# A change to a kernel

A Trainium2 kernel in raw Bass for eight cores. Each change is traced through the code before it is run; then its result is given, and at the end why.

## The reference

~~~python
import math
import jax, jax.numpy as jnp
from jax import lax
import numpy as np
D_MODEL = 2048
BATCH = 1
SEQ = 16384
DEPTH = 1
DEC_BATCH = 4
DEC_SEQ = 2048
PAST_LEN = 128
ATTN_WIDTH = D_MODEL // 2
HEAD_DIM = 64
N_HEADS = ATTN_WIDTH // HEAD_DIM
POOL_WIDTH = D_MODEL - ATTN_WIDTH
POOL_WINDOWS = (2, 4, 8, 16)
N_POOL_GROUPS = len(POOL_WINDOWS)
POOL_GROUP = POOL_WIDTH // N_POOL_GROUPS
DILATED_PATTERNS = ((128, 1), (512, 4), (2048, 16))
D_FF = 4 * D_MODEL
IN_WIDTH = 3 * ATTN_WIDTH + POOL_WIDTH
EPS = 1e-6
NEG = -1e30
kernel_name = "hybrid_dilated_attn_multiscale_pool_encoder"
def _rmsnorm(x, g):
    xf = x.astype(jnp.float32)
    y = xf * lax.rsqrt(jnp.mean(xf * xf, axis=-1, keepdims=True) + EPS)
    return (y * g.astype(jnp.float32)).astype(x.dtype)
def _alibi_slopes(n_heads):
    return jnp.asarray([2.0 ** (-8.0 * (h + 1) / n_heads) for h in range(n_heads)], dtype=jnp.float32)
def _block_size(L, r):
    bs = 1
    while bs * 2 <= r and L % (bs * 2) == 0:
        bs *= 2
    return bs
def _dilated_branch(q, k, v, slopes, window, dilation):
    B, T, H, Dh = q.shape
    d = dilation
    r = window // (2 * d)
    L = T // d
    bs = _block_size(L, r)
    nb = -(-r // bs)
    nblk = L // bs
    Kw = (2 * nb + 1) * bs
    pad = nb * bs
    def split(a):
        return a.reshape(B, L, d, H, Dh).transpose(0, 2, 3, 1, 4)
    qb = split(q).astype(jnp.float32).reshape(B, d, H, nblk, bs, Dh)
    kp = jnp.pad(split(k), ((0, 0), (0, 0), (0, 0), (pad, pad), (0, 0)))
    vp = jnp.pad(split(v), ((0, 0), (0, 0), (0, 0), (pad, pad), (0, 0)))
    idx = jnp.arange(nblk)[:, None] * bs + jnp.arange(Kw)[None, :]
    kw = kp[:, :, :, idx, :].astype(jnp.float32)
    vw = vp[:, :, :, idx, :].astype(jnp.float32)
    s = jnp.einsum('bchnqe,bchnke->bchnqk', qb, kw)
    qpos = jnp.arange(nblk)[:, None] * bs + jnp.arange(bs)[None, :]
    kpos = idx - pad
    dist = jnp.abs(qpos[:, :, None] - kpos[:, None, :])
    valid = (dist <= r) & (kpos[:, None, :] >= 0) & (kpos[:, None, :] < L)
    bias = -slopes[:, None, None, None] * (dist * d).astype(jnp.float32)[None]
    s = jnp.where(valid[None, None, None], s + bias[None, None], NEG)
    m = jnp.max(s, axis=-1, keepdims=True)
    p = jnp.exp(s - m)
    den = jnp.sum(p, axis=-1, keepdims=True)
    o = jnp.einsum('bchnqk,bchnke->bchnqe', p, vw) / den
    lse = (m + jnp.log(den))[..., 0]
    o = o.reshape(B, d, H, L, Dh).transpose(0, 3, 1, 2, 4).reshape(B, T, H, Dh)
    lse = lse.reshape(B, d, H, L).transpose(0, 3, 1, 2).reshape(B, T, H)
    return o, lse
def _dilated_attention(q, k, v):
    slopes = _alibi_slopes(q.shape[2])
    outs, lses = [], []
    for window, dil in DILATED_PATTERNS:
        o, lse = _dilated_branch(q, k, v, slopes, window, dil)
        outs.append(o)
        lses.append(lse)
    w = jax.nn.softmax(jnp.stack(lses, axis=0), axis=0)
    out = jnp.sum(w[..., None] * jnp.stack(outs, axis=0), axis=0)
    return out.astype(q.dtype)
def _multiscale_pool(u, pool_w, pool_scale):
    B, T, C = u.shape
    uf = u.astype(jnp.float32)
    cs = jnp.concatenate([jnp.zeros((B, 1, C), jnp.float32), jnp.cumsum(uf, axis=1)], axis=1)
    ug = uf.reshape(B, T, N_POOL_GROUPS, POOL_GROUP)
    csg = cs.reshape(B, T + 1, N_POOL_GROUPS, POOL_GROUP)
    t = jnp.arange(T)
    outs = []
    for g, w in enumerate(POOL_WINDOWS):
        lo = jnp.clip(t - w // 2, 0, T)
        hi = jnp.clip(t + w // 2, 0, T)
        ssum = csg[:, hi, g, :] - csg[:, lo, g, :]
        cnt = (hi - lo).astype(jnp.float32)[None, :, None]
        outs.append(ssum / cnt - ug[:, :, g, :])
    pooled = jnp.stack(outs, axis=2)
    y = jnp.einsum('btgc,gcd->btgd', pooled, pool_w.astype(jnp.float32)).reshape(B, T, C)
    return (y * pool_scale.astype(jnp.float32)).astype(u.dtype)
def _layer(x, ln1_g, w_in, pool_w, pool_scale, w_out, ln2_g, w1, w2):
    B, T, _ = x.shape
    h = _rmsnorm(x, ln1_g)
    proj = h @ w_in
    q = proj[..., :ATTN_WIDTH].reshape(B, T, N_HEADS, HEAD_DIM) * (HEAD_DIM ** -0.5)
    k = proj[..., ATTN_WIDTH:2 * ATTN_WIDTH].reshape(B, T, N_HEADS, HEAD_DIM)
    v = proj[..., 2 * ATTN_WIDTH:3 * ATTN_WIDTH].reshape(B, T, N_HEADS, HEAD_DIM)
    u = proj[..., 3 * ATTN_WIDTH:]
    attn = _dilated_attention(q, k, v).reshape(B, T, ATTN_WIDTH)
    pool = _multiscale_pool(u, pool_w, pool_scale)
    x = x + jnp.concatenate([attn, pool], axis=-1) @ w_out
    h = _rmsnorm(x, ln2_g)
    x = x + jnp.square(jax.nn.relu(h @ w1)) @ w2
    return x
def _trunk(x, ln1_g, w_in, pool_w, pool_scale, w_out, ln2_g, w1, w2, final_g):
    for l in range(DEPTH):
        x = _layer(x, ln1_g[l], w_in[l], pool_w[l], pool_scale[l], w_out[l], ln2_g[l], w1[l], w2[l])
    return _rmsnorm(x, final_g)
def setup_inputs(seed: int = 0) -> dict:
    key = jax.random.key(seed)
    ks = jax.random.split(key, 11)
    f32 = jnp.float32
    x_prompt = jax.random.normal(ks[0], (BATCH, SEQ, D_MODEL), f32)
    x_sample = jax.random.normal(ks[1], (DEC_BATCH, DEC_SEQ, D_MODEL), f32)
    ln1_g = 1.0 + 0.02 * jax.random.normal(ks[2], (DEPTH, D_MODEL), f32)
    w_in = jax.random.normal(ks[3], (DEPTH, D_MODEL, IN_WIDTH), f32) * D_MODEL ** -0.5
    pool_w = jax.random.normal(ks[4], (DEPTH, N_POOL_GROUPS, POOL_GROUP, POOL_GROUP), f32) * POOL_GROUP ** -0.5
    pool_scale = 1.0 + 0.1 * jax.random.normal(ks[5], (DEPTH, POOL_WIDTH), f32)
    w_out = jax.random.normal(ks[6], (DEPTH, D_MODEL, D_MODEL), f32) * D_MODEL ** -0.5
    ln2_g = 1.0 + 0.02 * jax.random.normal(ks[7], (DEPTH, D_MODEL), f32)
    w1 = jax.random.normal(ks[8], (DEPTH, D_MODEL, D_FF), f32) * D_MODEL ** -0.5
    w2 = jax.random.normal(ks[9], (DEPTH, D_FF, D_MODEL), f32) * D_FF ** -0.5
    final_g = 1.0 + 0.02 * jax.random.normal(ks[10], (D_MODEL,), f32)
    return {"x_prompt": x_prompt, "x_sample": x_sample, "ln1_g": ln1_g, "w_in": w_in,
            "pool_w": pool_w, "pool_scale": pool_scale, "w_out": w_out, "ln2_g": ln2_g,
            "w1": w1, "w2": w2, "final_g": final_g}
def reference(x_prompt, x_sample, ln1_g, w_in, pool_w, pool_scale, w_out, ln2_g, w1, w2, final_g):
    y_prompt = _trunk(x_prompt, ln1_g, w_in, pool_w, pool_scale, w_out, ln2_g, w1, w2, final_g)
    y_sample = _trunk(x_sample, ln1_g, w_in, pool_w, pool_scale, w_out, ln2_g, w1, w2, final_g)
    return (y_prompt, y_sample)
~~~

## The kernel

This version passes the check below. Parts that the changes do not touch are left out, as marked.

~~~python
import contextlib
import numpy as np
import concourse.bass as bass
import concourse.mybir as mybir
from concourse.bass_utils import run_bass_kernel_spmd
F32 = mybir.dt.float32
BF16 = mybir.dt.bfloat16
U8 = mybir.dt.uint8
AF = mybir.ActivationFunctionType
ALU = mybir.AluOpType
D = 2048
DFF = 8192
EPS = 1e-6
NCORES = 8
NROW = 5120
NOWN = 3072
VW = 1536
ENGS = ("pe", "act", "dve", "pool", "sp")
EPOCH = 16000
KB = 1024
FAR = 60000.0
class Op:
    __slots__ = ("eng", "fn", "dma", "waits", "marked", "sem", "val", "semkey", "seq", "clk",
                 "idx", "prio", "burst", "need", "users", "missing", "ready", "start", "end")
    def __init__(self, eng, fn, dma, semkey):
        self.eng, self.fn, self.dma, self.semkey = eng, fn, dma, semkey
        self.waits = []
        self.marked = False
        self.sem = None
        self.val = 0
        self.seq = 0
        self.clk = None
        self.need = set()
        self.users = []
def free_size(ap):
    n = 1
    for _, k in list(ap.ap)[1:]:
        n *= k
    return n
class Cost:
    def __init__(self, eng):
        self.eng = eng
        self.ns = 0.0
        self.land = 0.0
    def _vec(self, out, ins):
        n = free_size(out)
        if self.eng == "pool":
            self.ns = 100.0 + 2.25 * n
            return
        psum = any(x.tensor.name == "ps" for x in ins)
        half = all(_DTSIZE[x.dtype] == 2 for x in [out, *ins]) and not psum
        dims = max(len(list(x.ap)) for x in [out, *ins])
        per = 0.53 if half and dims < 5 else (1.7 if dims > 3 and psum else 1.06)
        self.ns = 150.0 + per * n
    def matmul(self, out, lhsT, rhs, start, stop, skip_group_check):
        n = free_size(rhs)
        self.ns = max(64.0, n / 2.4 + 3.0) * (4.2 if _DTSIZE[rhs.dtype] == 4 else 1.0)
    def activation(self, out, in_, func, scale=1.0):
        self.ns = 190.0 + 0.83 * free_size(out) + (0.0 if isinstance(scale, float) else 90.0)
    def tensor_tensor(self, out, in0, in1, op):
        self._vec(out, [in0, in1])
    def scalar_tensor_tensor(self, out, in0, scalar, in1, op0, op1):
        self._vec(out, [in0, in1])
    def tensor_scalar(self, out, in0, scalar1, scalar2, op0, op1=None):
        self._vec(out, [in0])
    def tensor_copy(self, out, in_):
        self._vec(out, [in_])
    def tensor_reduce(self, out, in_, op, axis):
        self._vec(in_, [in_])
    def memset(self, ap, value):
        self.ns = 150.0 + free_size(ap)
    def dma_start(self, out, in_):
        n = 1
        for _, k in list(in_.ap):
            n *= k
        run = list(out.ap)[-1][1] * _DTSIZE[out.dtype]
        self.land = n * max(_DTSIZE[in_.dtype], _DTSIZE[out.dtype]) / 300.0 * (1.4 if run < 512 else 1.0)
        self.ns = 700.0 if self.eng == "pool" else 400.0
class Sched:
    MARGIN = {"pe": 230.0, "act": 160.0, "dve": 150.0, "pool": 150.0}
    def __init__(self, nc):
        self.nc = nc
        self.ops = []
        self.last_w = {}
        self.readers = {}
        self.range = {}
        self.alias = None
        self.last_dma = {}
        self.urgent = False
        self.burst = None
    def reg(self, key, off, nbytes, p0=0, p1=128):
        assert self.alias is None and key not in self.range, key
        self.range[key] = (off, off + nbytes, p0, p1)
    def freeze(self):
        self.alias = {}
        items = list(self.range.items())
        for k, (a, b, p, q) in items:
            self.alias[k] = tuple(k2 for k2, (a2, b2, p2, q2) in items
                                  if k2 != k and a < b2 and a2 < b and p < q2 and p2 < q)
    def op(self, eng, fn, reads=(), writes=(), dma=False, semkey=None):
# ... lines 101 to 121 left out
        for r in reads:
            self.readers.setdefault(r, []).append(o)
        for r in writes:
            self.last_w[r] = o
            self.readers[r] = []
        self.ops.append(o)
        return o
    def pe(self, fn, reads=(), writes=()):
        return self.op("pe", fn, reads, writes)
    def act(self, fn, reads=(), writes=()):
        return self.op("act", fn, reads, writes)
    def dve(self, fn, reads=(), writes=()):
        return self.op("dve", fn, reads, writes)
    def evict(self, eng, fn, reads, writes):
        o = self.op(eng, fn, reads, writes)
        o.prio = (0, o.idx)
    def pool(self, fn, reads=(), writes=()):
        return self.op("pool", fn, reads, writes)
    def dma(self, eng, out, in_, reads=(), writes=(), semkey=None):
        if semkey is None:
            semkey = writes[0]
        return self.op(eng, lambda e: e.dma_start(out=out, in_=in_), reads, writes,
                       dma=True, semkey=semkey)
    def plan(self):
        cost = {e: Cost(e) for e in ENGS}
        for o in self.ops:
            o.missing = len(o.need)
            o.ready = 0.0
            for d in o.need:
                d.users.append(o)
        open_ = {e: [] for e in ENGS}
        for o in self.ops:
            if o.missing == 0:
                open_[o.eng].append(o)
        free = {e: 0.0 for e in ENGS}
        wire = 0.0
# ... lines 158 to 161 left out
        while True:
# ... lines 163 to 186 left out
            stale.add(e)
            order.append(o)
            for u in o.users:
                if u.eng == e and not o.dma:
# ... lines 191 to 199 left out
                if u.missing == 0:
                    open_[u.eng].append(u)
                    stale.add(u.eng)
        assert len(order) == len(self.ops)
        self.ops = order
    def place_waits(self):
        count = {}
        known_of = {e: {} for e in ENGS}
        for o in self.ops:
            eng = o.eng
            clockkey = ("dma", o.semkey) if o.dma else eng
            count[clockkey] = o.seq = count.get(clockkey, 0) + 1
            known = known_of[eng]
            best = {}
            for d in o.need:
                if d.eng == "pe" and eng == "pe" and not d.dma:
                    continue
                dk = ("dma", d.semkey) if d.dma else d.eng
                if known.get(dk, 0) < d.seq and (dk not in best or best[dk].seq < d.seq):
                    best[dk] = d
            keep = [(dk, d) for dk, d in best.items()
                    if not any(d2 is not d and d2.clk.get(dk, 0) >= d.seq for d2 in best.values())]
            for dk, d in keep:
                d.marked = True
                o.waits.append(d)
                for k, v in d.clk.items():
                    if known.get(k, 0) < v:
                        known[k] = v
                if known.get(dk, 0) < d.seq:
                    known[dk] = d.seq
            o.clk = dict(known)
            o.clk[clockkey] = max(o.clk.get(clockkey, 0), o.seq)
    def emit(self):
        nc = self.nc
# ... lines 234 to 237 left out
        def get_sem(key):
            if key not in sems:
                sems[key] = stack.enter_context(nc.semaphore("s%d" % len(sems)))
            return sems[key]
# ... lines 242 to 255 left out
        for o in self.ops:
            per[o.eng].append(o)
        def run(name, eng):
            for o in per[name]:
                for d in o.waits:
                    eng.wait_ge(d.sem, d.val)
                ins = o.fn(eng)
                if o.marked:
                    ins.then_inc(o.sem, 16 if o.dma else 1)
            if name == "sp":
                for o in final.values():
                    eng.wait_ge(o.sem, o.val)
        with nc.Block() as block:
            @block.tensor
            def _(e):
                run("pe", e)
            @block.scalar
            def _(e):
                run("act", e)
            @block.vector
            def _(e):
                run("dve", e)
            @block.gpsimd
            def _(e):
                run("pool", e)
            @block.sync
            def _(e):
                run("sp", e)
        stack.close()
_DTSIZE = {F32: 4, BF16: 2}
def class_of(r):
    return 4 * (r % 4) + r // 4
def build_program():
    nc = bass.Bass("TRN2", target_bir_lowering=False)
    def din(name, shape, dt=F32):
        return nc.dram_tensor(name, list(shape), dt, kind="ExternalInput").ap()
    xT = din("xT", [10 * 128, 16 * 512]).rearrange("(b p) (k t) -> b p k t", p=128, t=512)
    xh_d = din("xh", [128, 16 * 48])
    wk_d = din("wk", [8 * 128, 2048])
    wq_d = din("wq", [8 * 128, 2048])
    wu_d = din("wu", [8 * 128, 2048])
    wv_d = din("wv", [2 * 128, 16 * 512])
    wo_d = din("wo", [16 * 128, 2048])
    w1_d = din("w1", [64 * 128, 2048])
    w2_d = din("w2", [64 * 128, 2048])
    pw_d = din("pw", [128, 4 * 2 * 256])
    cols_d = din("cols", [128, 64])
    base_d = din("base", [3 * 128, 1216])
    er_d = din("er", [128, 3 * 4 * 16])
    yT = nc.dram_tensor("yT", [3 * 128, 16 * 1024], F32, kind="ExternalOutput").ap()
    yT = yT.rearrange("(u p) (m t) -> u p m t", p=128, t=1024)
    def scratch(name, shape, dt):
        return nc.dram_tensor(name, list(shape), dt).ap()
    KT = scratch("KT", [1024, NROW], BF16)
    VA = scratch("VA", [NROW, VW], BF16)
    QT = scratch("QT", [3 * 1024, 1024], BF16)
    HT = scratch("HT", [3 * 128, 16 * 1024], BF16).rearrange("(u p) (k t) -> u p k t", p=128, t=1024)
    AO = scratch("AO", [3 * 128, 8 * 1024], BF16).rearrange("(u p) (k t) -> u p k t", p=128, t=1024)
    R1 = scratch("R1", [128, NOWN], F32)
    S = Sched(nc)
    stack = contextlib.ExitStack()
    ARENA = 203 * KB
    arena = stack.enter_context(nc.sbuf_tensor("arena", [128, ARENA], U8))
    ones = stack.enter_context(nc.sbuf_tensor("ones", [128, 128], F32))
    cols = stack.enter_context(nc.sbuf_tensor("cols_sb", [128, 64], F32))
    er = stack.enter_context(nc.sbuf_tensor("er_sb", [128, 3 * 4 * 16], F32))
    hTh = stack.enter_context(nc.sbuf_tensor("hTh", [128, 16 * 48], BF16))
    uh = stack.enter_context(nc.sbuf_tensor("uh", [128, 8 * 48], F32))
    rsh = stack.enter_context(nc.sbuf_tensor("rsh", [128, 48], F32))
    rcol = [stack.enter_context(nc.sbuf_tensor("rcol%d" % i, [128, 4], F32)) for i in range(2)]
    ps = stack.enter_context(nc.psum_tensor("ps", [128, 4096], F32))
    g1c, g2c, gfc, psc = cols[:, 0:16], cols[:, 16:32], cols[:, 32:48], cols[:, 48:56]
    def tile(key, off, shape, dt, p0=0, p1=128):
        n = _DTSIZE[dt]
        for s in shape:
            n *= s
        assert off % 4 == 0 and off + n <= ARENA, (key, off, n)
        if key is not None:
            S.reg(key, off, n, p0, p1)
        a = arena[:, off:off + n].bitcast(dt)
        if len(shape) == 2:
            a = a.rearrange("p (a b) -> p a b", b=shape[1])
        elif len(shape) == 3:
            a = a.rearrange("p (a b c) -> p a b c", b=shape[1], c=shape[2])
        return a
    def bank(b):
        return ps[:, 512 * b:512 * b + 512]
    bank_rr = [0]
    bank_set = [list(range(8))]
    def next_bank():
        bank_rr[0] += 1
        return bank_set[0][bank_rr[0] % len(bank_set[0])]
    wk = [tile(("wk", m), 4 * KB * m, [16, 128], BF16) for m in range(8)]
    wv = []
    for n in range(2):
        for h in range(2):
            S.reg(("wv", n, h), 32 * KB + 16 * KB * n + 8 * KB * h, 8 * KB)
        wv.append(tile(None, 32 * KB + 16 * KB * n, [16, 512], BF16))
    wq = [tile(("wq", m), 64 * KB + 4 * KB * m, [16, 128], BF16) for m in range(8)]
    hT = []
    for i in range(2):
        for k in range(16):
            S.reg(("hT", i, k), 96 * KB + 16 * KB * i + KB * k, KB)
        hT.append(tile(None, 96 * KB + 16 * KB * i, [16, 512], BF16))
    NXS = 3
    xs = [tile(("xs", i), 128 * KB + 8 * KB * i, [4, 512], F32) for i in range(NXS)]
    sq = [tile(("sq", i), 152 * KB + 4 * KB * i, [1024], F32) for i in range(2)]
    acc = tile("acc", 160 * KB, [1024], F32)
    acc2 = acc[:, 0:512]
    rsB = [tile(("rsB", i), 166 * KB + 2 * KB * i, [512], F32) for i in range(2)]
    stk = [tile(("stk", i), 170 * KB + 4 * KB * i, [4, 512], BF16) for i in range(2)]
    stq = []
    for m in range(8):
        S.reg(("stq", m), 178 * KB + 2 * KB * m, 2 * KB)
    stq = tile(None, 178 * KB, [8, 1024], BF16)
    stv = [tile(("stv", i), 194 * KB + 3 * KB * i, [8, 192], BF16) for i in range(2)]
    xhs = tile("xhs", 200 * KB, [16, 48], F32)
    x0q = tile("x0q", 178 * KB, [4, 512], F32)
    xk = tile(None, 0, [16, 1024], BF16)
    h2 = xk
    for k in range(16):
        S.reg(("xk", k), 2 * KB * k, 2 * KB)
    yq = []
    for q in range(4):
        off = 32 * KB + 16 * KB * q
        for k in range(4):
            for j in range(4):
                S.reg(("y", 4 * q + k, j), off + 4 * KB * k + KB * j, KB)
        yq.append(tile(None, off, [4, 1024], F32))
    def y_ap(m, t0, n):
        return yq[m // 4][:, m % 4, t0:t0 + n]
    def y_res(m, t0, n):
        return [("y", m, j) for j in range(t0 // 256, (t0 + n) // 256)]
    NWR = 8
    wr = [tile(("wr", i), 96 * KB + 4 * KB * i, [16, 128], BF16) for i in range(NWR)]
    NW1, NW2 = 4, 6
    w1r = [tile(("w1r", i), 96 * KB + 4 * KB * i, [16, 128], BF16) for i in range(NW1)]
    w2r = [tile(("w2r", i), ((112 + 4 * i) if i < 4 else (144 + 4 * (i - 4))) * KB, [2048], BF16)
           for i in range(NW2)]
    w2x = [tile(("w2r", 6 + i), (168 + 4 * i) * KB, [2048], BF16) for i in range(2)]
    def w2_slot(n):
        l = n % 64
        i = l % NW2 if l < 60 else (6, 7, 0, 1)[l - 60]
        return i, (w2r + w2x)[i]
    at = tile(None, 128 * KB, [8, 1024], BF16)
    po = []
    for k in range(8):
        S.reg(("at", k), (128 + 2 * k) * KB, 2 * KB)
        po.append(tile(("po", k), ((144 + 2 * k) if k < 4 else (190 + 2 * (k - 4))) * KB, [1024], BF16))
    aT = []
    for i in range(2):
        for f in range(4):
            for h in range(2):
                S.reg(("aT", i, f, h), 128 * KB + 8 * KB * i + 2 * KB * f + KB * h, KB)
        aT.append(tile(None, 128 * KB + 8 * KB * i, [4, 1024], BF16))
    rl = [tile(("rl", i), 152 * KB + 2 * KB * i, [512], F32) for i in range(2)]
    frs = tile(None, 152 * KB, [1024], F32)
    r2b = tile(None, 156 * KB, [1024], F32)
    for h in range(2):
        S.reg(("r2b", h), 156 * KB + 2 * KB * h, 2 * KB)
    fsq = [tile(("fsq", i), 160 * KB + 2 * KB * i, [512], F32) for i in range(2)]
    facc = tile(None, 164 * KB, [1024], F32)
    for j in range(4):
        S.reg(("facc", j), 164 * KB + KB * j, KB)
        S.reg(("frs", j), 152 * KB + KB * j, KB)
    NXR = 3
    xr = []
    for i in range(NXR):
        for h in range(2):
            S.reg(("xr", i, h), (160 + 4 * i + 2 * h) * KB, 2 * KB)
        xr.append(tile(None, (160 + 4 * i) * KB, [1024], F32))
    osq = [tile(("osq", i), (172 + 4 * i) * KB, [1024], F32) for i in range(2)]
    oacc = tile("oacc", 180 * KB, [1024], F32)
    pw = tile("pw", 199 * KB, [4, 2, 256], BF16)
    UTW = 1040
    pools = []
    for tag, o in ((0, 32 * KB), (1, 160 * KB)):
        b_ = {"tag": tag}
        b_["ut"] = [tile(("ut", tag, i), o + 4160 * i, [UTW], F32) for i in range(2)]; o += 8320
        b_["sa"] = tile(("sa", tag), o, [UTW], F32); o += 4160
        b_["sb"] = tile(("sb", tag), o, [UTW], F32); o += 4160
        b_["pooled"] = []
        for i in range(2):
            for k in range(2):
                S.reg(("pooled", tag, i, k), o + 2 * KB * k, 2 * KB)
            b_["pooled"].append(tile(None, o, [2, 1024], BF16)); o += 4 * KB
        b_["r1b"] = tile(("r1b", tag), o, [1024], F32); o += 4 * KB
        assert o <= (64 if tag == 0 else 190) * KB, o
        pools.append(b_)
    def att_bufs(tag, place, nq, npt):
        b_ = {"tag": tag, "n": 0}
        def many(name, n, shape, dt, size):
            return [tile((name, tag, i), place[name] + size * i, shape, dt) for i in range(n)]
        b_["qt"] = many("qt", nq, [1024], BF16, 2 * KB)
        b_["kt"] = many("kt", nq, [3072], BF16, 6 * KB)
        for name, n in (("va1", 9), ("va16a", 16), ("va16b", 8)):
            b_[name] = tile((name, tag), place[name], [n, 192], BF16)
        for c in range(4):
            S.reg(("va4", tag, c), place["va4"] + 3 * 384 * c, 3 * 384)
        b_["va4"] = tile(None, place["va4"], [4, 3, 192], BF16)
        b_["tb1"] = tile(("tb1", tag), place["tb1"], [2, 512], BF16)
        b_["tb4"] = tile(("tb4", tag), place["tb4"], [2, 512], BF16)
        b_["tb16"] = tile(("tb16", tag), place["tb16"], [2, 192], BF16)
        b_["base"] = tile(("base", tag), place["base"], [1216], F32)
        b_["pt"] = many("pt", npt, [1024], BF16, 2 * KB)
        S.reg(("rc", tag, 0), place["rc"], 4 * KB, 64, 128)
        S.reg(("rc", tag, 1), place["rc"], 4 * KB, 0, 64)
        b_["rc"] = tile(None, place["rc"], [1024], F32)
        if "ao" in place:
            S.reg(("ao", tag, 0), place["ao"], 2 * KB, 0, 64)
            S.reg(("ao", tag, 1), place["ao"], 2 * KB, 64, 128)
            b_["ao"] = tile(None, place["ao"], [1024], BF16)
        return b_
    o = 64 * KB
    early_at = {"qt": o, "va16a": o + 4 * KB, "va4": o + 10 * KB, "va1": o + 10 * KB + 4608,
                "tb1": o + 10 * KB + 8064, "tb16": o + 12 * KB + 8064, "base": o + 12 * KB + 8832,
                "pt": o + 12 * KB + 13696, "ao": o + 16 * KB + 13696,
                "kt": 178 * KB, "rc": 190 * KB, "va16b": 200 * KB, "tb4": 164 * KB}
    assert early_at["ao"] + 2 * KB <= 96 * KB
    att0 = att_bufs(0, early_at, 2, 2)
    o = 160 * KB
    late_at = {"qt": o, "kt": o + 2 * KB, "va16a": o + 8 * KB, "va16b": o + 8 * KB, "va1": o + 14 * KB,
               "va4": o + 14 * KB, "tb1": o + 14 * KB + 4608, "tb4": o + 16 * KB + 4608,
               "tb16": o + 18 * KB + 4608, "base": o + 18 * KB + 4608 + 768,
               "pt": o + 18 * KB + 4608 + 768 + 4864}
    late_at["rc"] = late_at["pt"] + 4 * KB
    late_at["ao"] = late_at["rc"] + 4 * KB
    assert late_at["ao"] + 2 * KB <= 199 * KB, late_at["ao"]
    att1 = att_bufs(1, late_at, 1, 2)
    S.freeze()
    S.pool(lambda e: e.memset(ones[:], 1.0), writes=["ones"])
    S.dma("sp", cols[:], cols_d, writes=["cols"])
    def mm(out, lhsT, rhs, start, stop, reads, writes):
        S.pe(lambda e: e.matmul(out, lhsT=lhsT, rhs=rhs, start=start, stop=stop,
                                skip_group_check=True), reads, writes)
    def rsqrt_of(dst, src, reads, keys):
        S.dve(lambda e: e.tensor_scalar(out=dst, in0=src, scalar1=1.0 / D, scalar2=EPS,
                                        op0=ALU.mult, op1=ALU.add), reads=reads, writes=keys)
        S.act(lambda e: e.activation(out=dst, in_=dst, func=AF.Ln), reads=keys, writes=keys)
        S.act(lambda e: e.activation(out=dst, in_=dst, func=AF.Exp, scale=-0.5),
              reads=keys, writes=keys)
    KT_r = KT.rearrange("(m p) t -> p m t", p=128)
    QT_r = QT.rearrange("(u m p) t -> u p m t", p=128, m=8)
    BLOCKS = (2, 3, 4, 5, 6, 7, 0, 1, 8, 9)
    B0, B1 = BLOCKS[:2]
    def x_buf(b, q):
        i = (4 * b + q) % NXS
        return (x0q, "x0q") if (b, q) == (B0, 3) else (xs[i], ("xs", i))
    def load_x(b, q, after=()):
        xt, key = x_buf(b, q)
        S.dma("sp", xt, xT[b][:, 4 * q:4 * q + 4, :], reads=after, writes=[key])
    def prep(b, q):
        xt, xkey = x_buf(b, q)
        sl = b % 2
        xf = xt.rearrange("p a b -> p (a b)")
        for hf in range(2):
            idx = 2 * q + hf
            S.act(lambda e, hf=hf, idx=idx: e.activation(
                out=sq[idx % 2], in_=xf[:, 1024 * hf:1024 * hf + 1024], func=AF.Square),
                reads=[xkey], writes=[("sq", idx % 2)])
            if idx == 1:
                S.pool(lambda e: e.tensor_tensor(out=acc, in0=sq[0], in1=sq[1], op=ALU.add),
                       reads=[("sq", 0), ("sq", 1)], writes=["acc"])
            elif idx > 1:
                S.pool(lambda e, idx=idx: e.tensor_tensor(out=acc, in0=acc, in1=sq[idx % 2], op=ALU.add),
                       reads=["acc", ("sq", idx % 2)], writes=["acc"])
        for kk in range(4):
            kc = 4 * q + kk
            S.dve(lambda e, kk=kk, kc=kc: e.tensor_scalar(
                out=hT[sl][:, kc, :], in0=xt[:, kk, :], scalar1=g1c[:, kc:kc + 1], scalar2=None,
                op0=ALU.mult), reads=[xkey, "cols"], writes=[("hT", sl, kc)])
        if q == 3:
            S.pool(lambda e: e.tensor_tensor(out=acc2, in0=acc[:, 0:512], in1=acc[:, 512:1024], op=ALU.add),
                   reads=["acc"], writes=["acc"])
            if 2 <= b < 8:
                u, hf = (b - 2) // 2, b % 2
                S.dma("sp", HT[u][:, :, 512 * hf:512 * hf + 512], hT[sl],
                      reads=[("hT", sl, k) for k in range(16)], writes=[("HT", u, hf)],
                      semkey=("HTst", sl))
    def stats(b):
        sl = b % 2
        pb = next_bank()
        mm(bank(pb), ones[:], acc2, True, True, ["ones", "acc"], [("ps", pb)])
        rsqrt_of(rsB[sl], bank(pb), [("ps", pb)], [("rsB", sl)])
        pc = next_bank()
        for j in range(4):
            mm(ps[:, 512 * pc + j:512 * pc + j + 1], acc2[:, 128 * j:128 * j + 128], ones[:, 0:1],
               j == 0, True, ["ones", "acc"], [("ps", pc)])
        rsqrt_of(rcol[sl][:], ps[:, 512 * pc:512 * pc + 4], [("ps", pc)], [("rcol", sl)])
        if 2 <= b < 8:
            S.dma("sp", R1[:, 512 * (b - 2):512 * (b - 2) + 512], rsB[sl],
                  reads=[("rsB", sl)], writes=[("R1", b - 2)], semkey=("R1st", sl))
    def k_chunk(b, m):
        sl = b % 2
        pb = next_bank()
        for kc in range(16):
            mm(bank(pb), wk[m][:, kc, :], hT[sl][:, kc, :], kc == 0, kc == 15,
               [("hT", sl, kc), ("wk", m)], [("ps", pb)])
        g = m // 4
        def out():
            S.evict("dve", lambda e: e.tensor_tensor(out=stk[g][:, m % 4, :], in0=bank(pb), in1=rsB[sl], op=ALU.mult),
                  reads=[("ps", pb), ("rsB", sl)], writes=[("stk", g)])
            if m % 4 == 3:
                S.dma("sp", KT_r[:, 4 * g:4 * g + 4, 512 * b:512 * b + 512], stk[g],
                      reads=[("stk", g)], writes=[("KT", b, g)], semkey=("stkst", g))
        return out
    def q_chunk(b, m):
        sl = b % 2
        u, hf = (b - 2) // 2, b % 2
        pb = next_bank()
        for kc in range(16):
            mm(bank(pb), wq[m][:, kc, :], hT[sl][:, kc, :], kc == 0, kc == 15,
               [("hT", sl, kc), ("wq", m)], [("ps", pb)])
        dst = stq[:, m, :].rearrange("p (a b j) -> p a b j", a=4, b=4)[:, :, :, 32 * hf:32 * hf + 32]
        src = bank(pb).rearrange("p (j b a) -> p a b j", a=4, b=4)
        rsp = rsB[sl].rearrange("p (j b a) -> p a b j", a=4, b=4)
        S.evict("dve", lambda e: e.tensor_tensor(out=dst, in0=src, in1=rsp, op=ALU.mult),
              reads=[("ps", pb), ("rsB", sl)], writes=[("stq", m)])
        if hf == 1 and m == 7:
            S.dma("sp", QT_r[u], stq, reads=[("stq", k) for k in range(8)], writes=[("QT", u)],
                  semkey="stqst")
    def v_chunk(b, j, n):
        sl = b % 2
        pb = next_bank()
        i = (4 * b + j) % 2
        for kc in range(16):
            mm(bank(pb), hT[sl][:, kc, 128 * j:128 * j + 128], wv[n][:, kc, :], kc == 0, kc == 15,
               [("hT", sl, kc), ("wv", n, kc // 8)], [("ps", pb)])
        dst = stv[i][:, 4 * n:4 * n + 4, :].rearrange("p a (b c) -> p a b c", c=64)[:, :, 0:3:2, :]
        src = bank(pb).rearrange("p (a b c) -> p a b c", b=2, c=64)
        S.evict("act", lambda e: e.activation(out=dst, in_=src, func=AF.Copy, scale=rcol[sl][:, j:j + 1]),
              reads=[("ps", pb), ("rcol", sl)], writes=[("stv", i)])
        if n == 1:
            r0 = 512 * b + 128 * j
            S.dma("sp", VA[r0:r0 + 128, :], stv[i].rearrange("p a b -> p (a b)"),
                  reads=[("stv", i)], writes=[("VA", b, j)], semkey=("stvst", i))
    def load_slice(dst, key, src, m, after=()):
        S.dma("pool", dst.rearrange("p a b -> p (a b)") if len(dst.shape) == 3 else dst,
              src[128 * m:128 * m + 128, :], reads=after, writes=[key])
    landed = [x_buf(B0, 3)[1]]
    for q in range(4):
        load_x(B0, q)
    for m in range(8):
        load_slice(wk[m], ("wk", m), wk_d, m, landed if m > 0 else [])
    for m in range(8):
        load_slice(wq[m], ("wq", m), wq_d, m, landed)
    for n in range(2):
        for h in range(2):
            S.dma("pool", wv[n][:, 8 * h:8 * h + 8, :].rearrange("p a b -> p (a b)"),
                  wv_d[128 * n:128 * n + 128, 4096 * h:4096 * h + 4096], reads=landed, writes=[("wv", n, h)])
    for i in range(2):
        S.dve(lambda e, i=i: e.memset(stv[i][:, :, 64:128], 1.0), writes=[("stv", i)])
    for q in range(4):
        prep(B0, q)
    def load_rest():
        landed = [x_buf(B1, 3)[1]]
        S.dma("sp", er[:], er_d, reads=landed, writes=["er"])
        S.dma("sp", xhs.rearrange("p a b -> p (a b)"), xh_d, reads=landed, writes=["xhs"])
    def halo_prep():
        xf = xhs.rearrange("p a b -> p (a b)")
        for kc in range(16):
            S.dve(lambda e, kc=kc: e.tensor_scalar(
                out=hTh[:, 48 * kc:48 * kc + 48], in0=xhs[:, kc, :], scalar1=g1c[:, kc:kc + 1],
                scalar2=None, op0=ALU.mult), reads=["xhs", "cols"], writes=["hTh"])
        S.act(lambda e: e.activation(out=sq[0][:, 0:768], in_=xf, func=AF.Square),
              reads=["xhs"], writes=[("sq", 0)])
        S.dve(lambda e: e.tensor_reduce(out=sq[1][:, 0:48],
                                        in_=sq[0][:, 0:768].rearrange("p (k t) -> p t k", t=48),
                                        op=ALU.add, axis=mybir.AxisListType.X),
              reads=[("sq", 0)], writes=[("sq", 1)])
        pb = next_bank()
        mm(ps[:, 512 * pb:512 * pb + 48], ones[:], sq[1][:, 0:48], True, True, ["ones", ("sq", 1)],
           [("ps", pb)])
        rsqrt_of(rsh[:], ps[:, 512 * pb:512 * pb + 48], [("ps", pb)], ["rsh"])
    seq = []
    first = {}
    for b in BLOCKS:
        first[b] = len(seq)
        for m in range(8):
            seq.append((b, lambda b=b, m=m: k_chunk(b, m)))
        if 2 <= b < 8:
            for m in range(8):
                seq.append((b, lambda b=b, m=m: q_chunk(b, m)))
        for j in range(4):
            for n in range(2):
                seq.append((b, lambda b=b, j=j, n=n: v_chunk(b, j, n)))
    side = {}
    side.setdefault(0, []).append(lambda: stats(B0))
    for b0, b in zip(BLOCKS, BLOCKS[1:]):
        p0 = first[b0]
        for q in range(4):
            side.setdefault(p0 + 1 + q, []).append(
                lambda b=b, q=q: (load_x(b, q, [("wv", 1, 1)] if b == B1 else []), prep(b, q)))
        if b == B1:
            side.setdefault(p0 + 4, []).append(load_rest)
        side.setdefault(p0 + 12, []).append(lambda b=b: stats(b))
    side.setdefault(first[5] + 10, []).append(halo_prep)
    def load_hx(u):
        for q in range(4):
            S.dma("sp", xk[:, 4 * q:4 * q + 4, :], HT[u][:, 4 * q:4 * q + 4, :],
                  reads=[("HT", u, 0), ("HT", u, 1)], writes=[("xk", 4 * q + k) for k in range(4)],
                  semkey=("xk", q))
    UNITS = (1, 0, 2)
    def load_r1(u):
        tag = 0 if u == UNITS[0] else 1
        S.dma("sp", pools[tag]["r1b"], R1[:, 1024 * u:1024 * u + 1024],
              reads=[("R1", 2 * u), ("R1", 2 * u + 1)], writes=[("r1b", tag)])
    wr_n = [0]
    wr_list = [w for u in range(3) for w in [(wu_d, m) for m in range(8)] + [(wo_d, m) for m in range(16)]]
    def wr_load(n, end):
        if n < end:
            src, m = wr_list[n]
            load_slice(wr[n % NWR], ("wr", n % NWR), src, m)
    def wr_next():
        n = wr_n[0]
        wr_n[0] += 1
        return n
    def slice_chunk(n, rhs, hf):
        pb = next_bank()
        for kc in range(16):
            ap, key = rhs(kc)
            mm(bank(pb), wr[n % NWR][:, kc, :], ap[:, 512 * hf:512 * hf + 512], kc == 0, kc == 15,
               [key, ("wr", n % NWR)], [("ps", pb)])
        return pb
    def wr_start(pos):
        for n in range(24 * pos, 24 * pos + NWR):
            wr_load(n, len(wr_list))
    def u_job(u):
        tag = 0 if u == UNITS[0] else 1
        pos = UNITS.index(u)
        B = pools[tag]
        sa, sb = B["sa"], B["sb"]
        def rhs(kc):
            return xk[:, kc, :], ("xk", kc)
        for m in range(8):
            n = wr_next()
            g = m // 2
            w = 2 << g
            us = m % 2
            if pos == 0:
                pb = next_bank()
                for kc in range(16):
                    mm(ps[:, 512 * pb:512 * pb + 48], wr[n % NWR][:, kc, :], hTh[:, 48 * kc:48 * kc + 48],
                       kc == 0, kc == 15, ["hTh", ("wr", n % NWR)], [("ps", pb)])
                S.dve(lambda e, pb=pb, m=m: e.tensor_tensor(
                    out=uh[:, 48 * m:48 * m + 48], in0=ps[:, 512 * pb:512 * pb + 48], in1=rsh[:], op=ALU.mult),
                    reads=[("ps", pb), "rsh"], writes=["uh"])
            for hf in range(2):
                pb = slice_chunk(n, rhs, hf)
                S.evict("dve", lambda e, pb=pb, us=us, hf=hf: e.tensor_tensor(
                    out=B["ut"][us][:, 8 + 512 * hf:520 + 512 * hf], in0=bank(pb),
                    in1=B["r1b"][:, 512 * hf:512 * hf + 512], op=ALU.mult),
                    reads=[("ps", pb), ("r1b", tag)], writes=[("ut", tag, us)])
            wr_load(n + NWR, 24 * pos + 24)
            for side_, c0 in ((0, 0), (1, 1032)):
                S.dve(lambda e, us=us, m=m, side_=side_, c0=c0: e.tensor_copy(
                    out=B["ut"][us][:, c0:c0 + 8],
                    in_=uh[:, 48 * m + 16 * u + 8 * side_:48 * m + 16 * u + 8 * side_ + 8]),
                    reads=["uh"], writes=[("ut", tag, us)])
            uu = B["ut"][us]
            S.dve(lambda e, uu=uu: e.tensor_tensor(out=sa[:, 1:1040], in0=uu[:, 0:1039], in1=uu[:, 1:1040],
                                                   op=ALU.add), reads=[("ut", tag, us)], writes=[("sa", tag)])
            cur, oth, cn, on = sa, sb, ("sa", tag), ("sb", tag)
            lo, hi, sh = 1, 1040, 1
            for lvl in range(g):
                nlo, nhi = lo + sh, hi - sh
                S.dve(lambda e, cur=cur, oth=oth, nlo=nlo, nhi=nhi, sh=sh: e.tensor_tensor(
                    out=oth[:, nlo:nhi], in0=cur[:, nlo - sh:nhi - sh], in1=cur[:, nlo + sh:nhi + sh],
                    op=ALU.add), reads=[cn], writes=[on])
                cur, oth, cn, on = oth, cur, on, cn
                lo, hi = nlo, nhi
                sh *= 2
            e0 = (4 * u + g) * 16
            for c0, ec in ((8, e0), (1024, e0 + 8)):
                S.dve(lambda e, cur=cur, c0=c0, ec=ec: e.tensor_tensor(
                    out=cur[:, c0:c0 + 8], in0=cur[:, c0:c0 + 8], in1=er[:, ec:ec + 8], op=ALU.mult),
                    reads=[cn, "er"], writes=[cn])
            S.dve(lambda e, cur=cur, uu=uu, m=m, w=w, g=g: e.scalar_tensor_tensor(
                out=B["pooled"][g % 2][:, m % 2, :], in0=cur[:, 8:1032], scalar=1.0 / w, in1=uu[:, 8:1032],
                op0=ALU.mult, op1=ALU.subtract),
                reads=[cn, ("ut", tag, us)], writes=[("pooled", tag, g % 2, m % 2)])
            if m % 2 == 1:
                for dtl in range(2):
                    mo = 2 * g + dtl
                    for hf in range(2):
                        pb = next_bank()
                        for cc in range(2):
                            mm(bank(pb), pw[:, g, cc, 128 * dtl:128 * dtl + 128],
                               B["pooled"][g % 2][:, cc, 512 * hf:512 * hf + 512], cc == 0, cc == 1,
                               ["pw", ("pooled", tag, g % 2, cc)], [("ps", pb)])
                        S.act(lambda e, pb=pb, hf=hf, mo=mo: e.activation(
                            out=po[mo][:, 512 * hf:512 * hf + 512], in_=bank(pb), func=AF.Copy,
                            scale=psc[:, mo:mo + 1]), reads=[("ps", pb), "cols"], writes=[("po", mo)])
    def load_xr(u, m):
        i = (16 * u + m) % NXR
        S.dma("sp", xr[i].rearrange("p (b t) -> p b t", t=512),
              xT[2 + 2 * u:4 + 2 * u, :, m, :].rearrange("b p t -> p b t"),
              writes=[("xr", i, 0), ("xr", i, 1)], semkey=("xr", i))
    def o_job(u):
        pos = UNITS.index(u)
        def rhs(kc):
            return (at[:, kc, :], ("at", kc)) if kc < 8 else (po[kc - 8], ("po", kc - 8))
        for m in range(2):
            load_xr(u, m)
        for m in range(16):
            n = wr_next()
            i = (16 * u + m) % NXR
# ... lines 763 to 788 left out
    def load_qk(B, u, hp):
        tag, i = B["tag"], (8 * u + hp) % len(B["qt"])
        S.dma("sp", B["qt"][i], QT[1024 * u + 128 * hp:1024 * u + 128 * hp + 128, :],
              reads=[("QT", u)], writes=[("qt", tag, i)])
        S.dma("sp", B["kt"][i], KT[128 * hp:128 * hp + 128, 1024 * u:1024 * u + 3072],
              reads=[("KT", b, hp // 4) for b in range(2 * u, 2 * u + 6)], writes=[("kt", tag, i)])
    def vsrc(hp, row0, pat):
        return bass.AP(VA.tensor, VA.offset + row0 * VW + hp * 192, pat)
    def va_reads(u):
        return [("VA", b, j) for b in range(2 * u, 2 * u + 6) for j in range(4)]
# ... lines 799 to 814 left out
    def load_base(B, u):
        S.dma("sp", B["base"], base_d[128 * u:128 * u + 128, :], writes=[("base", B["tag"])])
    slopes = [2.0 ** (-8.0 * (h + 1) / 16) for h in range(16)]
    def gen_tab(B, kind, hp):
        name, b0, n = {0: ("tb1", 0, 512), 2: ("tb4", 512, 512), 3: ("tb16", 1024, 192)}[kind]
        for h in range(2):
            S.act(lambda e, h=h, sc=-slopes[2 * hp + h]: e.activation(
                out=B[name][:, h, :], in_=B["base"][:, b0:b0 + n], func=AF.Exp, scale=sc),
                reads=[("base", B["tag"])], writes=[(name, B["tag"])])
    ACC = (2, 4)
    def acc_ap(h, c0, n):
        return ps[:, 512 * ACC[h] + c0:512 * ACC[h] + c0 + n]
    def bc(ap, reps):
        a = [list(x) for x in ap.ap]
        return bass.AP(ap.tensor, ap.offset, a[:-1] + [[0, reps]] + a[-1:])
    def pair16(p8):
        r = 4 * (p8 % 4) + p8 // 4
        return slice(r, r + 3, 2)
# ... lines 833 to 837 left out
        def put(c0, n, keys, qsel):
            for h in range(2):
                p = slice(64 * h, 64 * h + 64)
                mm(ps[:, 512 * h + c0:512 * h + c0 + n], k_[p, keys], qg[(p, *qsel)], c0 == 0, True,
                   [("qt", tag, i), ("kt", tag, i)], [("ps", h)])
# ... lines 843 to 884 left out
        def view(t):
            return t.rearrange("p (h a c) -> p h a c", h=2, c=n) if n else t
# ... lines 887 to 892 left out
        def put(h, out, c0, v, rhs, vres):
            bk = ACC[h] + c0 // 512
            st = bk not in opened
            opened.add(bk)
            mm(out, v[:, 64 * h:64 * h + 128], rhs, st, True, [("pt", tag, pi), vres], [("ps", bk)])
# ... lines 898 to 951 left out
    BRANCH = ((0, (0, 1, 2, 3)), (1, (8, 9)), (2, (4, 5, 6, 7)), (3, (10, 11)))
    def head_pair(B, u, hp):
# ... lines 954 to 982 left out
        norm(B, u, hp)
    for i, (b, fn) in enumerate(seq):
        bank_set[0] = list(range(8)) if 2 <= b < 8 else [6, 7]
        evict = fn()
        if i > 0 and evict is not None:
            evict()
        for f in side.get(i, ()):
            f()
        if i == 0:
# ... lines 992 to 1003 left out
    def load_w1(n, end):
        if n < end:
            load_slice(w1r[n % NW1], ("w1r", n % NW1), w1_d, n % 64)
    def load_w2(n):
        i, dst = w2_slot(n)
        load_slice(dst, ("w2r", i), w2_d, n % 64)
    def load_at(u):
        for q in range(2):
            S.dma("sp", at[:, 4 * q:4 * q + 4, :], AO[u][:, 4 * q:4 * q + 4, :],
                  reads=[("AO", u, 4 * q + k) for k in range(4)],
                  writes=[("at", 4 * q + k) for k in range(4)], semkey=("at", q))
# ... lines 1015 to 1031 left out
    def ffn_y(u, gs, m, t0, nt):
        pb = next_bank()
        out = ps[:, 512 * pb:512 * pb + nt]
        todo = [(g, fc) for g in gs for fc in range(4)]
        for k, (g, fc) in enumerate(todo):
            n = 64 * u + 4 * g + fc
            i2, w2_ = w2_slot(n)
            mm(out, w2_[:, 128 * m:128 * m + 128], aT[g % 2][:, fc, t0:t0 + nt],
               k == 0, k == len(todo) - 1, [("aT", g % 2, fc, t0 // 512), ("w2r", i2)], [("ps", pb)])
        ya, yr = y_ap(m, t0, nt), y_res(m, t0, nt)
        S.evict("dve", lambda e: e.tensor_tensor(out=ya, in0=out, in1=ya, op=ALU.add),
              reads=[("ps", pb), *yr], writes=yr)
# ... lines 1044 to 1056 left out
    def fin_stats(t0, nt):
        pb = next_bank()
        out = ps[:, 512 * pb:512 * pb + nt]
        js = range(t0 // 256, (t0 + nt) // 256)
        mm(out, ones[:], facc[:, t0:t0 + nt], True, True, ["ones"] + [("facc", j) for j in js], [("ps", pb)])
        rsqrt_of(frs[:, t0:t0 + nt], out, [("ps", pb)], [("frs", j) for j in js])
    def fin_out(u, q, t0, nt):
        js = range(t0 // 256, (t0 + nt) // 256)
        for m in range(4 * q, 4 * q + 4):
            ya, yr = y_ap(m, t0, nt), y_res(m, t0, nt)
            S.dve(lambda e, m=m, ya=ya: e.scalar_tensor_tensor(
                out=ya, in0=ya, scalar=gfc[:, m:m + 1], in1=frs[:, t0:t0 + nt], op0=ALU.mult, op1=ALU.mult),
                reads=[*yr, "cols"] + [("frs", j) for j in js], writes=yr)
        S.dma("sp", yT[u][:, 4 * q:4 * q + 4, t0:t0 + nt], yq[q][:, :, t0:t0 + nt],
              reads=[r for m in range(4 * q, 4 * q + 4) for r in y_res(m, t0, nt)],
              writes=[("out", u, q, t0)], semkey=("yst", q, t0))
    NG = 16
    def a_group(u, g):
        for fc in range(4):
            for hf in range(2):
                ffn_a(u, g, fc, hf)
    def used_w2(u, g):
        for l in range(4 * g + NW2, 4 * g + NW2 + (6 if g == NG - 3 else 4)):
            load_w2(64 * u + l)
# ... lines 1081 to 1131 left out
    def put(diff, d, dead):
        return np.where((np.abs(diff) <= 64) & ~dead, np.abs(diff) * d, FAR)
# ... lines 1134 to 1149 left out
def _edges(pos, T):
    out = np.zeros((4, 16), dtype=np.float32)
    p = np.concatenate([pos[:8], pos[-8:]])
    for g, w in enumerate((2, 4, 8, 16)):
        lo = np.clip(p - w // 2, 0, T)
        hi = np.clip(p + w // 2, 0, T)
        out[g] = w / (hi - lo).astype(np.float32)
    return out
_NC_CACHE = {}
def kernel(x_prompt, x_sample, ln1_g, w_in, pool_w, pool_scale, w_out, ln2_g, w1, w2, final_g):
# ... lines 1160 to 1167 left out
    def slices(w):
        n = w.shape[1] // 128
        return f(w.reshape(16, 128, n, 128).transpose(2, 1, 0, 3)).reshape(n * 128, 2048)
    cols = np.zeros((128, 64), dtype=np.float32)
    cols[:, 0:16], cols[:, 16:32], cols[:, 32:48] = col(ln1_g), col(ln2_g), col(final_g)
    cols[:, 48:56] = col(pool_scale)
    wv = w_in[:, 2048:3072].reshape(16, 128, 2, 512).transpose(2, 1, 0, 3)
    common = {
        "wq": slices(w_in[:, 0:1024]), "wk": slices(w_in[:, 1024:2048]),
        "wv": f(wv).reshape(256, 8192), "wu": slices(w_in[:, 3072:4096]),
        "wo": slices(f(w_out).reshape(D, D)), "w1": slices(f(w1).reshape(D, DFF)),
        "w2": f(w2).reshape(DFF, D),
# ... lines 1180 to 1190 left out
    for c in range(NCORES):
        own = [3 * c + u for u in range(3)]
        rows = [line[b] if 0 <= b < len(line) else zero for b in range(3 * c - 1, 3 * c + 4)]
        x = np.concatenate(rows, axis=0)
        xT = f(x.reshape(10, 512, 16, 128).transpose(0, 3, 2, 1)).reshape(1280, 8192)
        xh = np.zeros((3, 2, 8, D), dtype=np.float32)
        bases, edges = [], np.zeros((3, 4, 16), dtype=np.float32)
        for u, b in enumerate(own):
            _, i, n = where[b]
            ml, mr = i > 0, i < n - 1
            bases.append(_base(ml, mr))
            edges[u] = _edges(np.arange(1024 * i, 1024 * i + 1024), 1024 * n)
            if ml:
# ... lines 1204 to 1210 left out
        m["er"] = f(np.broadcast_to(edges.reshape(1, 192), (128, 192)))
        in_maps.append(m)
    res = run_bass_kernel_spmd(nc, in_maps, core_ids=list(range(NCORES)))
    y_prompt = np.zeros_like(x_prompt)
# ... lines 1215 to 1226 left out
~~~

## The check

Each version is built for the chip and then run in the instruction-level simulator with its race detector on. The run must end, and the outputs must be finite and agree with the reference within bounds. A version can fail by a data race, a semaphore race, a deadlock, NaN or inf, wrong values, a read of memory that it has not written, or a refusal by the build. The simulator fills memory that was never written with NaN and refuses most reads of bytes that still belong to an earlier tile.

## Change 1, to the kernel above

~~~diff
--- before.py
+++ after.py
@@ -368,7 +368,7 @@
     for m in range(8):
         S.reg(("stq", m), 178 * KB + 2 * KB * m, 2 * KB)
     stq = tile(None, 178 * KB, [8, 1024], BF16)
-    stv = [tile(("stv", i), 194 * KB + 3 * KB * i, [8, 192], BF16) for i in range(2)]
+    stv = [tile(("stv", i), 194 * KB + 3 * KB * i, [8, 192], BF16) for i in range(3)]
     xhs = tile("xhs", 200 * KB, [16, 48], F32)
     x0q = tile("x0q", 178 * KB, [4, 512], F32)
     xk = tile(None, 0, [16, 1024], BF16)
@@ -577,7 +577,7 @@
     def v_chunk(b, j, n):
         sl = b % 2
         pb = next_bank()
-        i = (4 * b + j) % 2
+        i = j % 3 if b == B0 else (4 * b + j) % 2
         for kc in range(16):
             mm(bank(pb), hT[sl][:, kc, 128 * j:128 * j + 128], wv[n][:, kc, :], kc == 0, kc == 15,
                [("hT", sl, kc), ("wv", n, kc // 8)], [("ps", pb)])
@@ -603,7 +603,7 @@
         for h in range(2):
             S.dma("pool", wv[n][:, 8 * h:8 * h + 8, :].rearrange("p a b -> p (a b)"),
                   wv_d[128 * n:128 * n + 128, 4096 * h:4096 * h + 4096], reads=landed, writes=[("wv", n, h)])
-    for i in range(2):
+    for i in range(3):
         S.dve(lambda e, i=i: e.memset(stv[i][:, :, 64:128], 1.0), writes=[("stv", i)])
     for q in range(4):
         prep(B0, q)
@@ -636,9 +636,11 @@
         if 2 <= b < 8:
             for m in range(8):
                 seq.append((b, lambda b=b, m=m: q_chunk(b, m)))
-        for j in range(4):
+        rows = ((0, 1, 2), (3,)) if b == B0 else ((0,), (1,), (2,), (3,))
+        for js in rows:
             for n in range(2):
-                seq.append((b, lambda b=b, j=j, n=n: v_chunk(b, j, n)))
+                for j in js:
+                    seq.append((b, lambda b=b, j=j, n=n: v_chunk(b, j, n)))
     side = {}
     side.setdefault(0, []).append(lambda: stats(B0))
     for b0, b in zip(BLOCKS, BLOCKS[1:]):
~~~

### Trace

1. The diff in order.
   - `stv` grows from 2 to 3 tiles. The new key `("stv", 2)` covers 194 KB + 6 KB = 200 KB up to 203 KB.
   - In `v_chunk`, the slot for block B0 becomes `j % 3`, so j = 0,1,2,3 use 0,1,2,0. Other blocks keep `(4*b+j) % 2`.
   - The memset of columns 64:128 to 1.0 now covers slot 2.
   - `seq` for B0 becomes n=0 with j=0,1,2, then n=1 with j=0,1,2, then j=3 with n=0,1. Other blocks are unchanged.

2. Space and shape. A slot is 8·192·2 = 3072 bytes. It ends at 203·1024 = 207872, which equals `ARENA`, so the assert `off + n <= ARENA` holds with 0 bytes left. The memset is a DVE write of bf16 into SBUF, like the two before it.

3. Does the new order break a staging row? B0 = 2 has k at 0..7, q at 8..15 and v at 16..23. Positions 16,17,18 fill n=0 halves of slots 0,1,2. Positions 19,20,21 fill n=1 and issue the stores of rows 1024, 1152 and 1280. Positions 22,23 reuse slot 0 for j=3. That evict writes `("stv", 0)`, which the j=0 store reads, so the reader list keeps them apart. The count is still 8, so `first` is unchanged. Each chunk takes its own bank through `next_bank()`, keyed `("ps", pb)`. The order is sound.

4. The new store semkey `("stvst", 2)` gets its own semaphore through `get_sem`, used once at j=2. Its value assignment is in left-out lines of `emit`. Keys 0 and 1 still belong to one slot each, and each next use follows the previous store.

5. Who else owns 200..203 KB? `xhs = tile("xhs", 200 * KB, [16, 48], F32)` is 16·48·4 = 3072 bytes: exactly the same bytes. `pw` (199..203 KB) and att0's `va16b` (200..203 KB) also overlap. `freeze` lists them as aliases. Aliases can only give order; they do not preserve contents. The question is whether the lifetimes are disjoint.

6. Lifetime of `xhs`. In the side loop for b = B1, `p0 = first[b0]` with b0 = B0, so p0 = 0. `side.setdefault(p0 + 4, []).append(load_rest)` places the DMA into `xhs` after seq position 4. The reader, `halo_prep`, is at `first[5] + 10`, several blocks later. So `xhs` is live across positions 16..23 of B0, where slot 2 is used.

7. Lifetime of the ones. The slot 2 memset is traced before `prep(B0, q)`, hence before position 4. The `xhs` DMA then replaces all 3072 bytes. The evicts at positions 18 and 21 write only `[:, :, 0:3:2, :]`, that is columns 0:64 and 128:192 of each group. Nothing rewrites 64:128. Could a printed line set the ones again before j=2? The only printed memset of `stv` is the one at the start. The store at position 21 therefore sends `xh` bytes, read as bf16, into VA rows 1280..1407 in the place of the ones. The alias part of `op` is left out; if it orders overlapping keys, it enforces exactly this sequence.

8. What do those bytes hold? Each float32 of `xh` gives two bf16 numbers. The high half is an ordinary value; the low half is mantissa bits of a normal sample, close to random. A low half has exponent field 255 with chance about 1/256. The 8·64 ones positions hold 256 low halves per partition, and 128 partitions give 32768; halo columns left zero at sequence edges reduce this. About a hundred NaN or inf patterns remain on a core with neighbours.

9. Do they reach an output? `v[:, 64*h:64*h+128]` is the stationary operand in the PV matmul for both heads, so columns 64:128 produce the denominator. NaN times any probability, even a zero from `FAR`, is NaN in the sum. The exact arithmetic of `norm` is left out, but a NaN denominator cannot give a finite quotient. Row 1280 lies in unit 0's own range, so it is used.

10. The other direction: the evicts overwrite `xhs` columns with V values before `halo_prep` reads them, so `hTh`, `rsh` and `uh` are wrong too, for pooling at unit edges. Whether that read is ordered behind the evict depends on left-out lines of `op`; a race there is possible but not shown.

11. Other overlaps: later blocks use slots 0 and 1 only, so slot 2 ends at its B0 store. The `pw` and `va16b` loads are in left-out lines; nothing printed ties them to B0.

12. Weighing. The loss of the ones under the `xhs` load is certain on the traced order, and the damaged halo input accompanies it. The bytes are initialised and in bounds, so a never-written report is unlikely. Random low halves decoded as bf16 should bring NaN or inf into the attention sums before finite wrong values are compared. A race report is the lesser alternative.

Verdict before the run: it produces NaN or inf (chance of passing: 3 in 100).

### Result

The version produced NaN or inf.

~~~text
NonfiniteError: arena has 103 nan elements, 0.052388509114583336%
~~~

## Trying a fix

Steps 6 to 8 found it: 103 of 196608 elements is 0.0523885%, and 196608 is 128·1536, the slot 2 row stored at position 21. A repair must trace the `xhs` load after that store; `load_rest` at the end of B0 does so, which also cures step 10.

~~~diff
--- before.py
+++ after.py
@@ -650,5 +650,5 @@
                 lambda b=b, q=q: (load_x(b, q, [("wv", 1, 1)] if b == B1 else []), prep(b, q)))
         if b == B1:
-            side.setdefault(p0 + 4, []).append(load_rest)
+            side.setdefault(first[b] - 1, []).append(load_rest)
         side.setdefault(p0 + 12, []).append(lambda b=b: stats(b))
     side.setdefault(first[5] + 10, []).append(halo_prep)
~~~

`first[b] - 1` is position 23, after the slot 2 store at 21 and before `halo_prep`. The ones survive until that store, and no later evict touches slot 2. `("xs", 0)` still holds the B1 load at position 23, so the `landed` read keeps its meaning. The space total is unchanged. The remaining risk is the left-out alias code of `op`, which must hold the `xhs` load behind the store; other shared ranges likely rely on the same ordering. Chance of passing: 93 in 100.

The patched version passed the check.

The run confirms that `xhs` and slot 2 can share bytes when `load_rest` is traced after the store; the patched version was not run on a chip. The patch cures the fault and keeps the third slot and the new row order. It gives up tracing the `xhs` load early among the B0 chunks, and moves the `er` load too, which shares no bytes with slot 2. The word "must" in the fix is too strict: tracing `halo_prep` after the early load but before position 18, and setting the ones of slot 2 again before position 21, would also keep the two lifetimes apart (not run). The alias order stays a guess at left-out lines.

## Why change 1 failed

The rule comes from the code: a tile keeps its contents only while no other key over the same bytes is written, and an alias in `freeze` at most orders the accesses. Before the change the two `stv` slots ended at 200 KB, where `xhs` begins, so their ones, written once, outlasted the halo load. A chip would store the same bytes in place of the ones and compute wrong denominators (not run).

The trace in hindsight. The forecast was right, with the right cause. Steps 5 to 7 decided it. Step 8 says "About a hundred NaN or inf patterns remain on a core with neighbours"; 32768 / 256 is 128 with every halo column filled and fewer at a sequence edge, so the estimate holds. Step 12 says the low halves bring NaN "into the attention sums before finite wrong values are compared"; the element count points to the store, likely before any sum. Step 10's second fault, evicts over `xhs` before `halo_prep`, is absent from the patched version, where the load follows them. Its race, and the alias order in step 7, rest on left-out lines of `op`; the failing result leaves both open, and the passing run reports no race in the patched order.

To carry over. When a ring gains a slot at a fixed offset and part of each slot is initialised only once, list every key over the new bytes and check that none is written between that initialisation and the slot's last read. Check the other direction too: the slot must not be written between the write of such a key and its last read.
